# A change to a kernel

A Trainium2 kernel in Tile. Each change is traced through the code before it is run; then its result is given, and at the end why.

## The inputs

From the reference program:

~~~python
D_MODEL = 1024
BATCH = 1
SEQ = 1024
DEPTH = 2
DEC_BATCH = 8
DEC_SEQ = 16
PAST_LEN = 256
CHUNK = 64
N_A_LAYERS = max(1, DEPTH // 2)
N_B_LAYERS = DEPTH - N_A_LAYERS
HEAD_DIM = 64
FOX_HEADS = D_MODEL // HEAD_DIM
SWA_Q_HEADS = D_MODEL // HEAD_DIM
SWA_KV_HEADS = SWA_Q_HEADS // 4
SWA_GROUP = SWA_Q_HEADS // SWA_KV_HEADS
WINDOW = 128
WIN_CHUNKS = WINDOW // CHUNK
Q_BLOCK = 128
D_FF = -(-(8 * D_MODEL) // (3 * 256)) * 256
PLE_DIM = 256
EPS = 1e-6
SCALE = HEAD_DIM ** -0.5
kernel_name = 'yoco_fox_swa_sink_streaming_step'
_drawn_inputs = setup_inputs
def setup_inputs(seed: int = 0) -> dict:
    key = jax.random.key(seed)
    it = iter(jax.random.split(key, 40))
    f32 = jnp.float32
    D = D_MODEL
    def nrm(shape, scale=1.0):
        return jax.random.normal(next(it), shape, f32) * scale
    def gain(shape):
        return 1.0 + 0.02 * nrm(shape)
    swa_buf = min(WINDOW, PAST_LEN)
    return {
        'x_prompt': nrm((BATCH, SEQ, D)),
        'x_sample': nrm((DEC_BATCH, DEC_SEQ, D)),
        'cache_fox_k': nrm((N_A_LAYERS, DEC_BATCH, PAST_LEN, FOX_HEADS, HEAD_DIM)),
        'cache_fox_v': nrm((N_A_LAYERS, DEC_BATCH, PAST_LEN, FOX_HEADS, HEAD_DIM)),
        'cache_fox_logf': jax.nn.log_sigmoid(4.0 + nrm((N_A_LAYERS, DEC_BATCH, PAST_LEN, FOX_HEADS))),
        'cache_swa_k': nrm((DEC_BATCH, swa_buf, SWA_KV_HEADS, HEAD_DIM)),
        'cache_swa_v': nrm((DEC_BATCH, swa_buf, SWA_KV_HEADS, HEAD_DIM)),
        'p_prompt': nrm((DEPTH, BATCH, SEQ, PLE_DIM)),
        'p_sample': nrm((DEPTH, DEC_BATCH, DEC_SEQ, PLE_DIM)),
        'norm_mix_pre': gain((DEPTH, D)),
        'norm_mix_post': gain((DEPTH, D)),
        'norm_ffn_pre': gain((DEPTH, D)),
        'norm_ffn_post': gain((DEPTH, D)),
        'fox_w_in': nrm((N_A_LAYERS, D, 3 * FOX_HEADS * HEAD_DIM + FOX_HEADS), D ** -0.5),
        'fox_b_f': jnp.linspace(1.0, 6.0, FOX_HEADS, dtype=f32)[None, :] + 0.01 * nrm((N_A_LAYERS, FOX_HEADS)),
        'fox_w_out': nrm((N_A_LAYERS, FOX_HEADS * HEAD_DIM, D), (FOX_HEADS * HEAD_DIM) ** -0.5),
        'swa_w_q': nrm((N_B_LAYERS, D, SWA_Q_HEADS * HEAD_DIM), D ** -0.5),
        'swa_sinks': nrm((N_B_LAYERS, SWA_Q_HEADS), 0.5),
        'swa_w_out': nrm((N_B_LAYERS, SWA_Q_HEADS * HEAD_DIM, D), (SWA_Q_HEADS * HEAD_DIM) ** -0.5),
        'kv_norm': gain((D,)),
        'swa_w_kv': nrm((D, 2 * SWA_KV_HEADS * HEAD_DIM), D ** -0.5),
        'ffn_w_gate': nrm((DEPTH, D, D_FF), D ** -0.5),
        'ffn_w_up': nrm((DEPTH, D, D_FF), D ** -0.5),
        'ffn_w_down': nrm((DEPTH, D_FF, D), D_FF ** -0.5),
        'ple_norm': gain((DEPTH, D)),
        'ple_w_gate': nrm((DEPTH, D, D), D ** -0.5),
        'ple_b_gate': nrm((DEPTH, D), 0.02),
        'ple_w_proj': nrm((DEPTH, PLE_DIM, D), PLE_DIM ** -0.5),
    }
def setup_inputs(seed=0):
    import zlib
    import numpy as np
    out = dict(_drawn_inputs(seed))
    spreads = {}
    factors = {'norm_ffn_pre': 2.679,
     'norm_ffn_post': 3.822,
     'swa_sinks': 48.658,
     'kv_norm': 23.084,
     'ple_norm': 200.0,
     'ple_b_gate': 200.0}
    for name, (base, spread) in spreads.items():
        noise = np.random.default_rng([zlib.crc32(name.encode()), seed]).standard_normal(out[name].shape)
        drawn = base * np.exp(spread * noise) if base else spread * noise
        out[name] = __import__('jax').numpy.asarray(drawn.astype(out[name].dtype))
    for name, factor in factors.items():
        out[name] = (out[name] * factor).astype(out[name].dtype)
    return out
~~~

## The kernel

This version passes the check below. Parts that the changes do not touch are left out, as marked.

~~~python
from contextlib import ExitStack
import numpy as np
import concourse.bass as bass
import concourse.tile as tile
from concourse import mybir
from concourse._compat import with_exitstack
F32 = mybir.dt.float32
F32R = mybir.dt.float32r
I32 = mybir.dt.int32
AF = mybir.ActivationFunctionType
ALU = mybir.AluOpType
MULT, ADD, SUB, MIN = ALU.mult, ALU.add, ALU.subtract, ALU.min
P = 128
D = 1024
KT = 8
SEQ = 1024
T = 1152
C = 384
NC3 = 3
H = 16
HD = 64
NB = 8
FFT = 22
BIG = 1e30
EPS = 1e-6
RSQRT_MAGIC = float(0x5F3759DF)
(G_MIX0, G_MIX1, G_POST0, G_POST1, G_FFN0, G_FFN1, G_FPOST0, G_FPOST1,
 G_PLE0, G_PLE1, G_KV, B_PLE0, B_PLE1) = range(13)
@with_exitstack
def tile_kernel(ctx: ExitStack, tc: tile.TileContext, i, o, upto=99):
    nc = tc.nc
    PSUM = bass.MemoryType.PSUM
    cp = ctx.enter_context(tc.tile_pool(name="cp", bufs=1))
    dr = ctx.enter_context(tc.tile_pool(name="dr", bufs=1, space=bass.MemoryType.DRAM))
    wp = ctx.enter_context(tc.tile_pool(name="wp", bufs=6))
    ap_ = ctx.enter_context(tc.tile_pool(name="ap", bufs=9))
    def const(name, shape):
        t = cp.tile(shape, F32, name=name, tag=name)
        nc.sync.dma_start(t, i[name])
        return t
    gains = const("gains", [P, 13, KT])
    ident = const("ident", [P, P])
    ones = cp.tile([P, P], F32, name="ones", tag="ones")
    nc.vector.memset(ones, 1.0)
    q_d = dr.tile([D, T], F32, name="q_d")
    f_d = dr.tile([H, SEQ], F32, name="f_d")
    fs_d = dr.tile([P, 272], F32, name="fs_d")
    pp_d = dr.tile([2, D, T], F32, name="pp_d")
    h_d = dr.tile([D, T], F32, name="h_d")
    q2_d = dr.tile([D, T], F32, name="q2_d")
    xT, yT = i["xT"], o["yT"]
    kT_o, v_o, logf_o = o["kT"], o["v"], o["logf"]
# ... lines 53 to 55 left out
    dmaq = [nc.sync, nc.scalar]
    def act_slot(dt, name):
        return ap_.tile([P, KT, C], dt, name=name, tag="act")
    def round_r(eng, out, in_):
        if eng == "a":
            nc.scalar.copy(out, in_)
        elif eng == "v":
            nc.vector.tensor_copy(out, in_)
        else:
            nc.gpsimd.tensor_scalar(out, in_, 1.0, 1.0, op0=MULT, op1=MULT)
    def low_part(out, x, hi):
        nc.vector.tensor_tensor(out, x, hi.bitcast(F32), SUB)
    class Weights:
        def __init__(self, specs, eng="a", ahead=2, gain=None):
            self.specs, self.eng, self.ahead, self.gain = specs, eng, ahead, gain
            self.done = []
        def load(self, k):
            src, gain = self.specs[k]
            n = src.shape[-1]
            raw = wp.tile([P, 1024], F32, name="wraw", tag="wraw", bufs=2)
# ... lines 76 to 81 left out
            hi = wp.tile([P, 1024], F32R, name="whi", tag="whi")
            lo = wp.tile([P, 1024], F32R, name="wlo", tag="wlo")
# ... lines 84 to 86 left out
        def get(self, k):
            while len(self.done) < min(len(self.specs), k + 1 + self.ahead):
                self.load(len(self.done))
            return self.done[k]
    def units(ap, gain=None):
        return [(ap[u], None if gain is None else (gain[0], *gain[1](u))) for u in range(ap.shape[0])]
    def mm3(ps, w, a, first, last):
        nc.tensor.matmul(ps, w[0], a[0], start=first, stop=False)
        nc.tensor.matmul(ps, w[0], a[1], start=False, stop=False)
        nc.tensor.matmul(ps, w[1], a[0], start=False, stop=last)
    def feat(ps, unit, a, nk=KT):
        hi = unit[0].rearrange("p (k c) -> p k c", c=P)
        lo = unit[1].rearrange("p (k c) -> p k c", c=P)
        for k in range(nk):
            mm3(ps, (hi[:, k, :], lo[:, k, :]), (a[0][:, k, :], a[1][:, k, :]),
                k == 0, k == nk - 1)
    def stats(src):
        acc = tp.tile([P, C], F32, name="acc", tag="acc", bufs=1)
        for k in range(KT):
            if k == 0:
                nc.scalar.activation(acc, src[:, k, :], AF.Square)
                continue
            sq = tp.tile([P, C], F32, name="sq", tag="sq", bufs=2)
            nc.scalar.activation(sq, src[:, k, :], AF.Square)
            nc.vector.tensor_tensor(acc, acc, sq, ADD)
        ps = psst.tile([P, 512], F32, name="pstat", tag="st")
        nc.tensor.matmul(ps[:, :C], ones, acc, start=True, stop=True)
        v = tp.tile([P, C], F32, name="rv", tag="rv", bufs=1)
        t = tp.tile([P, C], F32, name="rt", tag="rt", bufs=1)
        r = tp.tile([P, C], F32, name="rr", tag="rr", bufs=2)
        nc.vector.tensor_scalar(v, ps[:, :C], 1.0 / D, EPS, op0=MULT, op1=ADD)
        nc.vector.tensor_scalar(t.bitcast(I32), v.bitcast(I32), 1, None, op0=ALU.logical_shift_right)
        nc.vector.tensor_scalar(r.bitcast(I32), t.bitcast(I32), -1.0, RSQRT_MAGIC, op0=MULT, op1=ADD)
        for _ in range(3):
            nc.vector.tensor_tensor(t, r, r, MULT)
            nc.vector.scalar_tensor_tensor(t, t, -0.5, v, MULT, MULT)
            nc.vector.scalar_tensor_tensor(r, t, 1.5, r, ADD, MULT)
        return r
    def normed(src, r, g):
        hi, lo = act_slot(F32R, "ahi"), act_slot(F32R, "alo")
        for k in range(KT):
            tmp = tp.tile([P, C], F32, name="tmp", tag="tmp", bufs=2)
            if g is None:
                nc.vector.tensor_tensor(tmp, src[:, k, :], r, MULT)
            else:
                nc.vector.scalar_tensor_tensor(tmp, src[:, k, :], gains[:, g, k:k + 1], r, MULT, MULT)
            round_r("a", hi[:, k, :], tmp)
            low_part(lo[:, k, :], tmp, hi[:, k, :])
        return hi, lo
    def fm(dram, c):
        return dram[:, c * C:(c + 1) * C].rearrange("(k p) t -> p k t", p=P)
    def residual(y, r, g, hsrc, c):
        hv = fm(hsrc, c)
        for k in range(KT):
            st = tp.tile([P, C], F32, name="st", tag="st", bufs=2)
            nc.sync.dma_start(st, hv[:, k, :])
            nc.vector.scalar_tensor_tensor(y[:, k, :], y[:, k, :], gains[:, g, k:k + 1], r, MULT, MULT)
            nc.vector.tensor_tensor(y[:, k, :], y[:, k, :], st, ADD)
    ph = ExitStack()
    tp = ph.enter_context(tc.tile_pool(name="tp1", bufs=1))
    psmm = ph.enter_context(tc.tile_pool(name="mm1", bufs=6, space=PSUM))
    psst = ph.enter_context(tc.tile_pool(name="st1", bufs=2, space=PSUM))
    x0 = []
    for c in range(NC3):
        xt = act_slot(F32, "x")
        for k in range(0, KT, 4):
            dmaq[(k // 4) % 2].dma_start(xt[:, k:k + 4, :], fm(xT, c)[:, k:k + 4, :])
        x0.append(xt)
    for l in range(2):
        praw = ap_.tile([P, 2, T], F32, name="praw", tag="act")
        nc.sync.dma_start(praw, i["pT"][l].rearrange("(k p) t -> p k t", p=P))
        phi = ap_.tile([P, 2, T], F32R, name="phi", tag="act")
        plo = ap_.tile([P, 2, T], F32R, name="plo", tag="act")
        for c in range(NC3):
            cs = slice(c * C, (c + 1) * C)
            round_r("a", phi[:, :, cs], praw[:, :, cs])
            low_part(plo[:, :, cs], praw[:, :, cs], phi[:, :, cs])
        W = Weights(units(i["w_pp"][l]), ahead=0)
        w0, w1 = W.get(0), W.get(1)
        for c in range(NC3):
            cs = slice(c * C, (c + 1) * C)
            for f in range(KT):
                fs = slice(f * P, (f + 1) * P)
                ps = psmm.tile([P, 512], F32, name="ps", tag="mm")
                for k, w in enumerate((w0, w1)):
                    mm3(ps[:, :C], (w[0][:, fs], w[1][:, fs]), (phi[:, k, cs], plo[:, k, cs]),
                        k == 0, k == 1)
                ev = tp.tile([P, C], F32, name="ev", tag="ev", bufs=4)
                nc.scalar.copy(ev, ps[:, :C])
                nc.sync.dma_start(pp_d[l][fs, cs], ev)
        if l == 0:
            a = []
            for c in range(NC3):
                r = stats(x0[c])
                a.append(normed(x0[c], r, G_MIX0))
    bf = tp.tile([P, H], F32, name="bf", tag="bf")
    nc.sync.dma_start(bf, i["b_f"].to_broadcast([P, H]))
    lf = tp.tile([P, 9, H], F32, name="lf", tag="lf")
    Wv = Weights(units(i["w_va"]) + units(i["w_vb"]) + units(i["w_vc"]))
    for piece, (n, col) in enumerate(((272, 0), (384, 256), (384, 640))):
        us = [Wv.get(4 * piece + u) if u < 3 else None for u in range(4)]
        for blk in range(9):
            ahi, alo = a[blk // 3]
            ts = slice((blk % 3) * P, (blk % 3 + 1) * P)
            ps = psmm.tile([P, 512], F32, name="ps", tag="mm")
# ... lines 192 to 199 left out
            ev = tp.tile([P, C], F32, name="ev", tag="ev", bufs=4)
# ... lines 201 to 205 left out
        if piece == 0:
            sh = [P, 9, H]
            m_ = tp.tile(sh, F32, name="lsm", tag="lsm")
            e_ = tp.tile(sh, F32, name="lse", tag="lse")
            s_ = tp.tile(sh, F32, name="lss", tag="lss")
            t_ = tp.tile(sh, F32, name="lst", tag="lst")
            nc.vector.tensor_scalar(m_, lf, 0.0, None, op0=MIN)
            nc.vector.scalar_tensor_tensor(e_, m_, 2.0, lf, MULT, SUB)
            nc.scalar.activation(e_, e_, AF.Exp)
# ... lines 215 to 218 left out
            nc.vector.tensor_scalar(e_, t_, 2.0 / 17, 2.0 / 15, op0=MULT, op1=ADD)
            for n_ in (13, 11, 9, 7, 5, 3, 1):
                nc.vector.tensor_tensor(e_, e_, t_, MULT)
                nc.vector.tensor_scalar(e_, e_, 2.0 / n_, None, op0=ADD)
            nc.vector.tensor_tensor(e_, e_, s_, MULT)
            nc.vector.tensor_tensor(lf, m_, e_, SUB)
            nc.sync.dma_start(logf_o.rearrange("(b p) h -> p b h", p=P), lf)
            tri = wp.tile([P, 1024], F32, name="tri", tag="wraw", bufs=2)
            nc.sync.dma_start(tri, i["tri"])
            fsb = tp.tile([H, SEQ], F32, name="fsb", tag="fsb")
            for half in range(2):
                ps = psmm.tile([P, 512], F32, name="ps", tag="mm")
# ... lines 231 to 238 left out
            clf = tp.tile([P, 2, P], F32, name="clf", tag="clf")
            nc.sync.dma_start(clf, i["clogf"].rearrange("(j p) r -> p j r", p=P))
            bd = tp.tile([P, 8], F32, name="bd", tag="bd")
            nc.sync.dma_start(bd, i["bd"])
            tri16 = tp.tile([P, 16], F32, name="tri16", tag="tri16")
            nc.sync.dma_start(tri16, i["tri16"])
            nlf = tp.tile([P, 8, H], F32, name="nlf", tag="nlf")
            nc.vector.tensor_tensor(nlf, lf[:, 8, :].unsqueeze(1).to_broadcast([P, 8, H]),
                                    bd.unsqueeze(2).to_broadcast([P, 8, H]), MULT)
            ps = psmm.tile([P, 512], F32, name="ps", tag="mm")
# ... lines 249 to 251 left out
            fs = tp.tile([P, 272], F32, name="fs", tag="fs")
# ... lines 253 to 255 left out
    for u in range(16):
        for c in range(NC3):
            ps = psmm.tile([P, 512], F32, name="ps", tag="mm")
            feat(ps[:, :C], Wqk.get(u), a[c])
            ev = tp.tile([P, C], F32, name="ev", tag="ev", bufs=4)
# ... lines 261 to 270 left out
    ph = ExitStack()
    tp = ph.enter_context(tc.tile_pool(name="tp2", bufs=1))
    pS = ph.enter_context(tc.tile_pool(name="pS", bufs=4, space=PSUM))
    pT = ph.enter_context(tc.tile_pool(name="pT", bufs=2, space=PSUM))
    pV = ph.enter_context(tc.tile_pool(name="pV", bufs=2, space=PSUM))
    cmask = tp.tile([P, P], F32, name="cmask", tag="cmask")
    nc.sync.dma_start(cmask, i["cmask"])
    oc = [act_slot(F32, "oc") for _ in range(NC3)]
    def split_dup(src_rows, name):
        raw = wp.tile([P, SEQ], F32, name=name, tag="wraw", bufs=2)
        nc.sync.dma_start(raw[:HD, :], src_rows)
        nc.sync.dma_start(raw[HD:, :], src_rows)
        return raw
    smask = tp.tile([P, 16], F32, name="smask", tag="smask")
    nc.sync.dma_start(smask, i["smask"])
    hm = tp.tile([P, P], F32, name="hm", tag="hm")
    nc.sync.dma_start(hm, i["hm"])
    sel = tp.tile([P, 64], F32, name="sel", tag="sel")
    nc.sync.dma_start(sel, i["sel"])
    qz = []
    for n_ in range(2):
        z = tp.tile([P, KT, 32], F32, name=f"qz{n_}", tag=f"qz{n_}")
# ... lines 293 to 296 left out
    def heads_out(ps, rl, dst):
        om = tp.tile([P, P], F32, name="om", tag="om", bufs=2)
        nc.vector.scalar_tensor_tensor(om, ps, rl, hm, MULT, MULT)
        po = pT.tile([P, 512], F32, name="po", tag="T")
        nc.tensor.matmul(po[:, :64], om, sel, start=True, stop=True)
        nc.scalar.copy(dst, po[:, :64].rearrange("p (k t) -> p k t", t=16))
    def fox_sample(b):
# ... lines 304 to 307 left out
        kn = tp.tile([P, KT, 16], F32, name="kn", tag="kn", bufs=2)
        nc.sync.dma_start(kn, ksv[:, :, bt])
        vn = tp.tile([16, D], F32, name="vn", tag="vn", bufs=1)
        nc.sync.dma_start(vn, v_o[SEQ + b * 16:SEQ + (b + 1) * 16, :])
        for g in range(2):
            kc = wp.tile([P, 4, 256], F32, name="kc", tag="whi")
            nc.sync.dma_start(kc, i["ckT"][b, g * 512:(g + 1) * 512, :].rearrange("(k p) t -> p k t", p=P))
            vc = wp.tile([P, 2, 512], F32, name="vc", tag="wlo")
            nc.sync.dma_start(vc, i["cv"][b, :, g * 512:(g + 1) * 512].rearrange("(j p) c -> p j c", p=P))
            fr = tp.tile([P, 272], F32, name="fr", tag="fr", bufs=2)
# ... lines 318 to 321 left out
            ps = pS.tile([P, 512], F32, name="sS", tag="S")
# ... lines 323 to 330 left out
            mn = tp.tile([P, 1], F32, name="smn", tag="smn", bufs=2)
            l = tp.tile([P, 1], F32, name="sl", tag="sl", bufs=2)
# ... lines 333 to 336 left out
            pt = pT.tile([P, 512], F32, name="sT", tag="T")
# ... lines 338 to 340 left out
            pts = tp.tile([P, 384], F32, name="pts", tag="pts", bufs=2)
            nc.vector.tensor_copy(pts[:, :256], pt[:, :256])
            nc.scalar.copy(pts[:16, 256:384], pt[:16, 256:384])
            pv = pV.tile([P, 512], F32, name="sV", tag="V")
            for j in range(3):
                for pr in range(4):
# ... lines 347 to 350 left out
                    else:
                        nc.tensor.matmul(pv[rows, :P], pts[:16, 256 + pr * 32:256 + (pr + 1) * 32],
                                         vn[:, (g * 4 + pr) * P:(g * 4 + pr + 1) * P], start=False, stop=True)
            heads_out(pv[:, :P], l, oc[2][:, g * 4:g * 4 + 4, 256 + b * 16:256 + (b + 1) * 16])
    for hp in range(8):
        vp = wp.tile([P, NB, P], F32, name="vp", tag="wlo")
        nc.sync.dma_start(vp, v_o[:SEQ, hp * P:(hp + 1) * P].rearrange("(j p) c -> p j c", p=P))
        st, FB, FD = [], [], []
        for e in range(2):
            h = 2 * hp + e
            rows = slice(h * HD, (h + 1) * HD)
            s = ap_.tile([P, 3, SEQ], F32R, name="qk", tag="act")
# ... lines 363 to 369 left out
            fb = tp.tile([P, SEQ], F32, name="FB", tag="FB", bufs=2)
            nc.sync.dma_start(fb, f_d[h:h + 1, :].to_broadcast([P, SEQ]))
            fd = tp.tile([P, NB, P], F32, name="FD", tag="FD", bufs=2)
# ... lines 373 to 376 left out
        for m in range(4):
            PT = []
            for e in range(2):
                s = st[e]
                pt_sb = ap_.tile([P, 8, 256], F32, name="PT", tag="act")
                PT.append(pt_sb)
                for qi in range(2):
                    qb = 2 * m + qi
                    nk = (qb + 1) * P
                    tt = tp.tile([P, SEQ], F32, name="tt", tag="tt", bufs=2)
                    mn = None
                    for k0 in range(0, nk, 512):
                        w = min(512, nk - k0)
                        ps = pS.tile([P, 512], F32, name="S", tag="S")
# ... lines 391 to 401 left out
                        for (c0, cw, bias) in pieces:
                            mo = tp.tile([P, 1], F32, name="mn", tag="mn", bufs=8)
# ... lines 404 to 407 left out
                    l = tp.tile([P, 1], F32, name="l", tag="l", bufs=4)
# ... lines 409 to 411 left out
                    for j0 in range(0, qb + 1, 4):
                        nj = min(4, qb + 1 - j0)
                        pt = pT.tile([P, 512], F32, name="pT", tag="T")
                        for j in range(nj):
                            nc.tensor.transpose(pt[:, j * P:(j + 1) * P], tt[:, (j0 + j) * P:(j0 + j + 1) * P], ident)
                        dst = pt_sb[:, j0:j0 + nj, qi * P:(qi + 1) * P]
# ... lines 418 to 422 left out
            pv = pV.tile([P, 512], F32, name="pV", tag="V")
            nj = 2 * m + 2
            for j in range(nj):
                q0 = P if j == nj - 1 else 0
                for e in range(2):
                    nc.tensor.matmul(pv[e * HD:(e + 1) * HD, q0:256], vp[:, j, e * HD:(e + 1) * HD],
                                     PT[e][:, j, q0:], start=j == 0, stop=j == nj - 1)
# ... lines 430 to 441 left out
    def layer_tail(l, oc):
        nonlocal tp, psmm, psst
        ph = ExitStack()
        tp = ph.enter_context(tc.tile_pool(name=f"tpt{l}", bufs=1))
        psmm = ph.enter_context(tc.tile_pool(name=f"mmt{l}", bufs=6, space=PSUM))
        psst = ph.enter_context(tc.tile_pool(name=f"stt{l}", bufs=2, space=PSUM))
        hprev = xT if l == 0 else h_d
        lag = 2
        def split_o(c):
            hi, lo = act_slot(F32R, "ohi"), act_slot(F32R, "olo")
            for k in range(KT):
                round_r("a", hi[:, k, :], oc[c][:, k, :])
                low_part(lo[:, k, :], oc[c][:, k, :], hi[:, k, :])
            return hi, lo
        def skewed(W, body):
            for s_ in range(KT + lag * (NC3 - 1)):
                for c in range(NC3):
                    f = s_ - c * lag
                    if 0 <= f < KT:
                        body(f, c, W.get(f))
# ... lines 462 to 464 left out
        def out_body(f, c, w):
            if mix[c] is None:
                mix[c] = act_slot(F32, "mix")
            ps = psmm.tile([P, 512], F32, name="ps", tag="mm")
            feat(ps[:, :C], w, oa[c])
            nc.scalar.copy(mix[c][:, f, :], ps[:, :C])
            if f == KT - 1:
                r = stats(mix[c])
                residual(mix[c], r, G_POST0 + l, hprev, c)
                nc.sync.dma_start(fm(h_d, c), mix[c])
                r = stats(mix[c])
                a[c] = normed(mix[c], r, G_FFN0 + l)
        skewed(Weights(units(i["w_out"][l]), ahead=1), out_body)
# ... lines 478 to 482 left out
        W = Weights(specs, ahead=1)
        NG = FFT // 2
        y = [None] * NC3
        b = [None] * NC3
        for g in range(NG):
            u0 = 6 * g
            hid = {}
            def gu(fi, c):
                wg, wu = W.get(u0 + 2 * fi), W.get(u0 + 2 * fi + 1)
                pg = psmm.tile([P, 512], F32, name="pg", tag="mm")
                feat(pg[:, :C], wg, a[c])
                sil = tp.tile([P, C], F32, name="sil", tag="sq", bufs=2)
                nc.scalar.activation(sil, pg[:, :C], AF.Silu)
                pu = psmm.tile([P, 512], F32, name="pu", tag="mm")
                feat(pu[:, :C], wu, a[c])
                hf = tp.tile([P, C], F32, name="hf", tag="tmp", bufs=2)
                nc.vector.tensor_tensor(hf, sil, pu[:, :C], MULT)
                hi = tp.tile([P, C], F32R, name="hhi", tag="hhi", bufs=6)
                lo = tp.tile([P, C], F32R, name="hlo", tag="hlo", bufs=6)
                round_r("a", hi, hf)
                low_part(lo, hf, hi)
                hid[fi, c] = (hi, lo)
            def down(c):
                if g == 0:
                    y[c] = act_slot(F32, "y")
                wd = [W.get(u0 + 4), W.get(u0 + 5)]
                for f in range(KT):
                    fs = slice(f * P, (f + 1) * P)
                    ps = psmm.tile([P, 512], F32, name="pd", tag="mm")
                    for fi in range(2):
                        mm3(ps[:, :C], (wd[fi][0][:, fs], wd[fi][1][:, fs]), hid[fi, c], fi == 0, fi == 1)
                    if g == 0:
                        nc.scalar.copy(y[c][:, f, :], ps[:, :C])
                    else:
                        nc.vector.tensor_tensor(y[c][:, f, :], y[c][:, f, :], ps[:, :C], ADD)
# ... lines 518 to 533 left out
        def ple_body(f, c, w):
            fs, cs = slice(f * P, (f + 1) * P), slice(c * C, (c + 1) * C)
            pp = tp.tile([P, C], F32, name="pp", tag="hhi", bufs=6)
            nc.sync.dma_start(pp, pp_d[l][fs, cs])
            ps = psmm.tile([P, 512], F32, name="ps", tag="mm")
            feat(ps[:, :C], w, b[c])
            gt = tp.tile([P, C], F32, name="gt", tag="hlo", bufs=6)
            nc.scalar.activation(gt, ps[:, :C], AF.Sigmoid, bias=gains[:, B_PLE0 + l, f:f + 1])
            nc.vector.tensor_tensor(gt, gt, pp, MULT)
            nc.vector.tensor_tensor(y[c][:, f, :], y[c][:, f, :], gt, ADD)
            if l == 1:
                nc.sync.dma_start(yT[fs, cs], y[c][:, f, :])
            elif f == KT - 1:
                nc.sync.dma_start(fm(h_d, c), y[c])
                if upto >= 4:
                    r = stats(y[c])
                    a2.append(normed(y[c], r, None))
        a2 = []
        skewed(Weights(units(i["w_pg"][l]), ahead=1), ple_body)
        return ph, a2
    ph, a = layer_tail(0, oc)
# ... lines 555 to 563 left out
    W = Weights(spec, ahead=2)
    Ks = [ap_.tile([P, 4, 2, C], F32R, name="Ks", tag="act") for _ in range(NC3)]
    for c in range(NC3):
        cs = slice(c * C, (c + 1) * C)
        for u in range(2):
            ps = psmm.tile([P, 512], F32, name="ps", tag="mm")
            feat(ps[:, :C], W.get(u), a[c])
            ev = tp.tile([P, C], F32, name="ev", tag="hhi", bufs=6)
            nc.scalar.copy(ev, ps[:, :C])
            nc.sync.dma_start(skT_o[u * P:(u + 1) * P, cs], ev)
            for e in range(2):
                kd = tp.tile([P, C], F32, name="kd", tag="hlo", bufs=6)
# ... lines 576 to 581 left out
        for blk in range(3):
            ts = slice(blk * P, (blk + 1) * P)
            ps = psmm.tile([P, 512], F32, name="ps", tag="mm")
# ... lines 585 to 590 left out
            ev = tp.tile([P, C], F32, name="ev", tag="hhi", bufs=6)
            nc.scalar.copy(ev[:, :256], ps[:, :256])
            nc.sync.dma_start(sv_o[c * C + blk * P:c * C + (blk + 1) * P, :], ev[:, :256])
    for u in range(KT):
        for c in range(NC3):
            ps = psmm.tile([P, 512], F32, name="ps", tag="mm")
            feat(ps[:, :C], W.get(4 + u), a[c])
            ev = tp.tile([P, C], F32, name="ev", tag="hhi", bufs=6)
# ... lines 599 to 601 left out
    ph = ExitStack()
    tp = ph.enter_context(tc.tile_pool(name="tp8", bufs=1))
    pS = ph.enter_context(tc.tile_pool(name="pS8", bufs=4, space=PSUM))
    pT = ph.enter_context(tc.tile_pool(name="pT8", bufs=2, space=PSUM))
    pV = ph.enter_context(tc.tile_pool(name="pV8", bufs=2, space=PSUM))
    sk = tp.tile([P, H], F32, name="sk", tag="sk")
    nc.sync.dma_start(sk, i["sinks"].to_broadcast([P, H]))
    nsk = tp.tile([P, H], F32, name="nsk", tag="nsk")
    nc.vector.tensor_scalar(nsk, sk, -1.0, None, op0=MULT)
    skr = tp.tile([P, 2], F32, name="skr", tag="skr")
    nc.sync.dma_start(skr, i["sink_rows"])
    nskr = tp.tile([P, 2], F32, name="nskr", tag="nskr")
    nc.vector.tensor_scalar(nskr, skr, -1.0, None, op0=MULT)
    hm = tp.tile([P, P], F32, name="hm", tag="hm")
    nc.sync.dma_start(hm, i["hm"])
    sel = tp.tile([P, 64], F32, name="sel", tag="sel")
    nc.sync.dma_start(sel, i["sel"])
    sab = tp.tile([P, 2, 144], F32, name="sab", tag="sab")
    nc.sync.dma_start(sab, i["sab"].rearrange("u p k -> p u k"))
    Vs = ap_.tile([P, NB, 256], F32, name="Vs", tag="act")
    nc.sync.dma_start(Vs, sv_o[:SEQ, :].rearrange("(j p) c -> p j c", p=P))
    oc = [act_slot(F32, "oc") for _ in range(NC3)]
    def softmax_sink(tt, w, mn, sink_col):
        l = tp.tile([P, 1], F32, name="l", tag="l", bufs=6)
        es = tp.tile([P, 1], F32, name="es", tag="es", bufs=6)
        nc.scalar.activation(tt, tt, AF.Exp, bias=mn, scale=-1.0, accum_out=l)
        nc.scalar.activation(es, sink_col, AF.Exp, bias=mn, scale=1.0)
        nc.vector.tensor_tensor(l, l, es, ADD)
        nc.vector.reciprocal(l, l)
        return l
    for c in range(NC3):
        blocks = [n for n in range(3 * c, 3 * c + 3) if n < NB]
        for u in range(2):
            Qs = ap_.tile([P, 8, C], F32R, name="Qs", tag="act")
            AB = []
            for e in range(2):
                ab = tp.tile([P, 4, 256], F32, name="ab", tag="ab", bufs=2)
                nc.sync.dma_start(ab, i["ab"][2 * u + e].rearrange("g p k -> p g k"))
                AB.append(ab)
                for g0 in range(0, 4, 2):
                    raw = wp.tile([P, 2, C], F32, name="q2raw", tag="wraw", bufs=2)
# ... lines 643 to 649 left out
            for n in blocks:
                nw = P if n == 0 else 256
                PT = []
                qo = (n % 3) * P
                for e in range(2):
                    kv = 2 * u + e
                    pt_sb = tp.tile([P, 2, 512], F32, name="PT", tag="PT", bufs=3)
                    PT.append(pt_sb)
                    for g in range(4):
                        hd = 4 * kv + g
                        lq = Qs[:, e * 4 + g, qo:qo + P]
                        ps = pS.tile([P, 512], F32, name="S", tag="S")
                        tt = tp.tile([P, 256], F32, name="tt", tag="tt", bufs=4)
# ... lines 663 to 679 left out
                        for (p0, w, t0, a0) in cols:
                            mo = tp.tile([P, 1], F32, name="mn", tag="mn", bufs=8)
# ... lines 682 to 687 left out
                        pt = pT.tile([P, 512], F32, name="pT", tag="T")
# ... lines 689 to 696 left out
                pv = pV.tile([P, 512], F32, name="pV", tag="V")
# ... lines 698 to 705 left out
    for n_ in range(2):
        z = tp.tile([P, 2, 4, 32], F32, name=f"qz{n_}", tag=f"qz{n_}")
# ... lines 708 to 711 left out
    for b in range(8):
# ... lines 713 to 717 left out
        kc = tp.tile([P, 2, 144], F32, name="kc", tag="kc", bufs=2)
        nc.sync.dma_start(kc[:, :, :128], i["sckT"][b].rearrange("(u p) t -> p u t", p=P))
        nc.sync.dma_start(kc[:, :, 128:], k2v[:, :, bt])
        vc = tp.tile([P, 256], F32, name="vc", tag="vc", bufs=2)
        nc.sync.dma_start(vc, i["scvf"][b])
        vn = tp.tile([16, 256], F32, name="vn", tag="vn", bufs=2)
        nc.sync.dma_start(vn, sv_o[SEQ + b * 16:SEQ + (b + 1) * 16, :])
        for u in range(2):
            ps = pS.tile([P, 512], F32, name="sS", tag="S")
            nc.tensor.matmul(ps[:, :144], z[:, u].rearrange("p g t -> p (g t)"), kc[:, u, :], start=True, stop=True)
            mn = tp.tile([P, 1], F32, name="mn", tag="mn", bufs=8)
            tt = tp.tile([P, 256], F32, name="tt", tag="tt", bufs=4)
# ... lines 730 to 732 left out
            pt = pT.tile([P, 512], F32, name="sT", tag="T")
            nc.tensor.transpose(pt[:, :P], tt[:, :P], ident)
            nc.tensor.transpose(pt[:16, P:256], tt[:, P:144], ident)
            pts = tp.tile([P, 256], F32, name="pts", tag="pts", bufs=2)
            nc.vector.tensor_copy(pts[:, :P], pt[:, :P])
            nc.scalar.copy(pts[:16, P:256], pt[:16, P:256])
            pv = pV.tile([P, 512], F32, name="sV", tag="V")
# ... lines 740 to 747 left out
    ph, _ = layer_tail(1, oc)
    ph.close()
_OUTS = {
# ... lines 751 to 753 left out
def _by_out(w):
    k, f = w.shape
    return w.reshape(k // P, P, f // P, P).transpose(2, 1, 0, 3).reshape(f // P, P, k)
def _by_k(w, nk):
    k, n = w.shape
    return w.reshape(k // (P * nk), nk, P, n).transpose(0, 2, 1, 3).reshape(k // (P * nk), P, nk * n)
def _layout(x):
# ... lines 761 to 799 left out
    r["cmask"] = np.where(n[None, :] <= n[:, None], 0, BIG).astype(f)
# ... lines 801 to 812 left out
    g_, e_, t_ = n // 32, n // 16 % 2, n % 16
# ... lines 814 to 829 left out
    return tuple(np.ascontiguousarray(x) for x in out)
def kernel(**inputs):
# ... lines 832 to 836 left out
    for name, a in laid.items():
        arrays[f"in_{name}"] = a
        ii[name] = nc.dram_tensor(f"in_{name}", a.shape, mybir.dt.from_np(a.dtype), kind="ExternalInput").ap()
    for name, shape in _OUTS.items():
        oo[name] = nc.dram_tensor(f"out_{name}", shape, F32, kind="ExternalOutput").ap()
# ... lines 842 to 846 left out
~~~

## The check

Each version is built for the chip and then run in the instruction-level simulator with its race detector on. The run must end, and the outputs must be finite and agree with the reference within bounds. A version can fail by a data race, a semaphore race, a deadlock, NaN or inf, wrong values, a read of memory that it has not written, or a refusal by the build. The simulator fills memory that was never written with NaN and refuses most reads of bytes that still belong to an earlier tile. Tile gives a tile its slot at its first write; tiles of one tag take their slots in the order in which the code first writes them, while other ready work may be reordered; a deadlock over slots is found when the kernel is built.

## Change 1, to the kernel above

~~~diff
--- before.py
+++ after.py
@@ -24,6 +24,8 @@
 BIG = 1e30
 EPS = 1e-6
 RSQRT_MAGIC = float(0x5F3759DF)
+ROUND_MAGIC = 12582912.0
+HP = 1000
 (G_MIX0, G_MIX1, G_POST0, G_POST1, G_FFN0, G_FFN1, G_FPOST0, G_FPOST1,
  G_PLE0, G_PLE1, G_KV, B_PLE0, B_PLE1) = range(13)
 @with_exitstack
@@ -42,6 +44,7 @@
     ident = const("ident", [P, P])
     ones = cp.tile([P, P], F32, name="ones", tag="ones")
     nc.vector.memset(ones, 1.0)
+    row32 = const("row32", [P, 3, P])
     q_d = dr.tile([D, T], F32, name="q_d")
     f_d = dr.tile([H, SEQ], F32, name="f_d")
     fs_d = dr.tile([P, 272], F32, name="fs_d")
@@ -109,18 +112,27 @@
             sq = tp.tile([P, C], F32, name="sq", tag="sq", bufs=2)
             nc.scalar.activation(sq, src[:, k, :], AF.Square)
             nc.vector.tensor_tensor(acc, acc, sq, ADD)
+        R3 = 3 * 32
         ps = psst.tile([P, 512], F32, name="pstat", tag="st")
-        nc.tensor.matmul(ps[:, :C], ones, acc, start=True, stop=True)
-        v = tp.tile([P, C], F32, name="rv", tag="rv", bufs=1)
-        t = tp.tile([P, C], F32, name="rt", tag="rt", bufs=1)
+        for j in range(3):
+            nc.tensor.matmul(ps[32 * j:32 * j + 32, :P], ones[:, :32], acc[:, j * P:(j + 1) * P],
+                             start=True, stop=True)
+        v = tp.tile([R3, P], F32, name="rv", tag="rv", bufs=2)
+        t = tp.tile([R3, P], F32, name="rt", tag="rt", bufs=2)
+        y = tp.tile([R3, P], F32, name="ry", tag="ry", bufs=2)
+        nc.vector.tensor_scalar(v, ps[:R3, :P], 1.0 / D, EPS, op0=MULT, op1=ADD)
+        nc.vector.tensor_scalar(t.bitcast(I32), v.bitcast(I32), 1, None, op0=ALU.logical_shift_right)
+        nc.vector.tensor_scalar(y.bitcast(I32), t.bitcast(I32), -1.0, RSQRT_MAGIC, op0=MULT, op1=ADD)
+        for _ in range(3):
+            nc.vector.tensor_tensor(t, y, y, MULT)
+            nc.vector.scalar_tensor_tensor(t, t, -0.5, v, MULT, MULT)
+            nc.vector.scalar_tensor_tensor(y, t, 1.5, y, ADD, MULT)
+        pr = psst.tile([P, 512], F32, name="prms", tag="st")
+        for j in range(3):
+            nc.tensor.matmul(pr[:, j * P:(j + 1) * P], row32[:R3, j, :], y,
+                             start=j == 0, stop=j == 2)
         r = tp.tile([P, C], F32, name="rr", tag="rr", bufs=2)
-        nc.vector.tensor_scalar(v, ps[:, :C], 1.0 / D, EPS, op0=MULT, op1=ADD)
-        nc.vector.tensor_scalar(t.bitcast(I32), v.bitcast(I32), 1, None, op0=ALU.logical_shift_right)
-        nc.vector.tensor_scalar(r.bitcast(I32), t.bitcast(I32), -1.0, RSQRT_MAGIC, op0=MULT, op1=ADD)
-        for _ in range(3):
-            nc.vector.tensor_tensor(t, r, r, MULT)
-            nc.vector.scalar_tensor_tensor(t, t, -0.5, v, MULT, MULT)
-            nc.vector.scalar_tensor_tensor(r, t, 1.5, r, ADD, MULT)
+        nc.scalar.copy(r, pr[:, :C])
         return r
     def normed(src, r, g):
         hi, lo = act_slot(F32R, "ahi"), act_slot(F32R, "alo")
@@ -133,6 +145,17 @@
             round_r("a", hi[:, k, :], tmp)
             low_part(lo[:, k, :], tmp, hi[:, k, :])
         return hi, lo
+    def exp_neg(out, z, n, r):
+        nc.vector.tensor_scalar(z, z, -87.0, None, op0=ALU.max)
+        nc.vector.tensor_scalar(n, z, 1.4426950408889634, ROUND_MAGIC, op0=MULT, op1=ADD)
+        nc.vector.tensor_scalar(n, n, ROUND_MAGIC, None, op0=SUB)
+        nc.vector.scalar_tensor_tensor(r, n, -0.693359375, z, MULT, ADD)
+        nc.vector.scalar_tensor_tensor(r, n, 2.12194440e-4, r, MULT, ADD)
+        nc.vector.tensor_scalar(out, r, 1.0 / 5040, None, op0=MULT)
+        for c_ in (720, 120, 24, 6, 2, 1):
+            nc.vector.scalar_tensor_tensor(out, out, 1.0 / c_, r, ADD, MULT)
+        nc.vector.tensor_scalar(n.bitcast(I32), n, 127.0, float(2 ** 23), op0=ADD, op1=MULT)
+        nc.vector.scalar_tensor_tensor(out, out, 1.0, n, ADD, MULT)
     def fm(dram, c):
         return dram[:, c * C:(c + 1) * C].rearrange("(k p) t -> p k t", p=P)
     def residual(y, r, g, hsrc, c):
@@ -146,39 +169,45 @@
     tp = ph.enter_context(tc.tile_pool(name="tp1", bufs=1))
     psmm = ph.enter_context(tc.tile_pool(name="mm1", bufs=6, space=PSUM))
     psst = ph.enter_context(tc.tile_pool(name="st1", bufs=2, space=PSUM))
-    x0 = []
-    for c in range(NC3):
-        xt = act_slot(F32, "x")
-        for k in range(0, KT, 4):
-            dmaq[(k // 4) % 2].dma_start(xt[:, k:k + 4, :], fm(xT, c)[:, k:k + 4, :])
-        x0.append(xt)
-    for l in range(2):
+    def ple_load(l):
         praw = ap_.tile([P, 2, T], F32, name="praw", tag="act")
-        nc.sync.dma_start(praw, i["pT"][l].rearrange("(k p) t -> p k t", p=P))
-        phi = ap_.tile([P, 2, T], F32R, name="phi", tag="act")
-        plo = ap_.tile([P, 2, T], F32R, name="plo", tag="act")
         for c in range(NC3):
             cs = slice(c * C, (c + 1) * C)
-            round_r("a", phi[:, :, cs], praw[:, :, cs])
-            low_part(plo[:, :, cs], praw[:, :, cs], phi[:, :, cs])
+            nc.sync.dma_start(praw[:, :, cs], i["pT"][l][:, cs].rearrange("(k p) t -> p k t", p=P))
         W = Weights(units(i["w_pp"][l]), ahead=0)
-        w0, w1 = W.get(0), W.get(1)
-        for c in range(NC3):
-            cs = slice(c * C, (c + 1) * C)
-            for f in range(KT):
-                fs = slice(f * P, (f + 1) * P)
-                ps = psmm.tile([P, 512], F32, name="ps", tag="mm")
-                for k, w in enumerate((w0, w1)):
-                    mm3(ps[:, :C], (w[0][:, fs], w[1][:, fs]), (phi[:, k, cs], plo[:, k, cs]),
-                        k == 0, k == 1)
-                ev = tp.tile([P, C], F32, name="ev", tag="ev", bufs=4)
-                nc.scalar.copy(ev, ps[:, :C])
-                nc.sync.dma_start(pp_d[l][fs, cs], ev)
-        if l == 0:
-            a = []
-            for c in range(NC3):
-                r = stats(x0[c])
-                a.append(normed(x0[c], r, G_MIX0))
+        return praw, (W.get(0), W.get(1))
+    def x_load(c):
+        xt = act_slot(F32, "x")
+        for k in range(0, KT, 2):
+            dmaq[(k // 2) % 2].dma_start(xt[:, k:k + 2, :], fm(xT, c)[:, k:k + 2, :])
+        return xt
+    def ple_project(l, pw, c):
+        praw, w2 = pw
+        cs = slice(c * C, (c + 1) * C)
+        phl = tp.tile([P, 2, 2, C], F32R, name="phl", tag="phl")
+        round_r("a", phl[:, 0], praw[:, :, cs])
+        low_part(phl[:, 1], praw[:, :, cs], phl[:, 0])
+        for f in range(KT):
+            fs = slice(f * P, (f + 1) * P)
+            ps = psmm.tile([P, 512], F32, name="ps", tag="mm")
+            for k, w in enumerate(w2):
+                mm3(ps[:, :C], (w[0][:, fs], w[1][:, fs]), (phl[:, 0, k], phl[:, 1, k]),
+                    k == 0, k == 1)
+            ev = tp.tile([P, C], F32, name="ev", tag="ev", bufs=4)
+            nc.scalar.copy(ev, ps[:, :C])
+            nc.sync.dma_start(pp_d[l][fs, cs], ev)
+    a = [None] * NC3
+    pw = ple_load(0)
+    x0 = [x_load(c) for c in range(NC3)]
+    ple_project(0, pw, 0)
+    a[0] = normed(x0[0], stats(x0[0]), G_MIX0)
+    ple_project(0, pw, 1)
+    ple_project(0, pw, 2)
+    a[1] = normed(x0[1], stats(x0[1]), G_MIX0)
+    pw = ple_load(1)
+    for c in range(NC3):
+        ple_project(1, pw, c)
+    a[2] = normed(x0[2], stats(x0[2]), G_MIX0)
     bf = tp.tile([P, H], F32, name="bf", tag="bf")
     nc.sync.dma_start(bf, i["b_f"].to_broadcast([P, H]))
     lf = tp.tile([P, 9, H], F32, name="lf", tag="lf")
@@ -211,19 +240,18 @@
             t_ = tp.tile(sh, F32, name="lst", tag="lst")
             nc.vector.tensor_scalar(m_, lf, 0.0, None, op0=MIN)
             nc.vector.scalar_tensor_tensor(e_, m_, 2.0, lf, MULT, SUB)
-            nc.scalar.activation(e_, e_, AF.Exp)
+            exp_neg(e_, e_, s_, t_)
             nc.vector.tensor_scalar(s_, e_, 2.0, None, op0=ADD)
             nc.vector.reciprocal(s_, s_)
             nc.vector.tensor_tensor(s_, s_, e_, MULT)
             nc.vector.tensor_tensor(t_, s_, s_, MULT)
-            nc.vector.tensor_scalar(e_, t_, 2.0 / 17, 2.0 / 15, op0=MULT, op1=ADD)
-            for n_ in (13, 11, 9, 7, 5, 3, 1):
-                nc.vector.tensor_tensor(e_, e_, t_, MULT)
-                nc.vector.tensor_scalar(e_, e_, 2.0 / n_, None, op0=ADD)
-            nc.vector.tensor_tensor(e_, e_, s_, MULT)
+            nc.vector.tensor_scalar(e_, t_, 2.0 / 17, None, op0=MULT)
+            for n_ in (15, 13, 11, 9, 7, 5, 3):
+                nc.vector.scalar_tensor_tensor(e_, e_, 2.0 / n_, t_, ADD, MULT)
+            nc.vector.scalar_tensor_tensor(e_, e_, 2.0, s_, ADD, MULT)
             nc.vector.tensor_tensor(lf, m_, e_, SUB)
             nc.sync.dma_start(logf_o.rearrange("(b p) h -> p b h", p=P), lf)
-            tri = wp.tile([P, 1024], F32, name="tri", tag="wraw", bufs=2)
+            tri = tp.tile([P, 1024], F32, name="tri", tag="tri")
             nc.sync.dma_start(tri, i["tri"])
             fsb = tp.tile([H, SEQ], F32, name="fsb", tag="fsb")
             for half in range(2):
@@ -270,9 +298,9 @@
         return
     ph = ExitStack()
     tp = ph.enter_context(tc.tile_pool(name="tp2", bufs=1))
-    pS = ph.enter_context(tc.tile_pool(name="pS", bufs=4, space=PSUM))
+    pS = ph.enter_context(tc.tile_pool(name="pS", bufs=5, space=PSUM))
     pT = ph.enter_context(tc.tile_pool(name="pT", bufs=2, space=PSUM))
-    pV = ph.enter_context(tc.tile_pool(name="pV", bufs=2, space=PSUM))
+    pV = ph.enter_context(tc.tile_pool(name="pV", bufs=1, space=PSUM))
     cmask = tp.tile([P, P], F32, name="cmask", tag="cmask")
     nc.sync.dma_start(cmask, i["cmask"])
     oc = [act_slot(F32, "oc") for _ in range(NC3)]
@@ -307,12 +335,12 @@
         nc.sync.dma_start(z[HD:, :, 16:32], qsv[HD:, :, bt])
         kn = tp.tile([P, KT, 16], F32, name="kn", tag="kn", bufs=2)
         nc.sync.dma_start(kn, ksv[:, :, bt])
-        vn = tp.tile([16, D], F32, name="vn", tag="vn", bufs=1)
-        nc.sync.dma_start(vn, v_o[SEQ + b * 16:SEQ + (b + 1) * 16, :])
         for g in range(2):
-            kc = wp.tile([P, 4, 256], F32, name="kc", tag="whi")
+            vn = tp.tile([16, 512], F32, name="vn", tag="vn", bufs=1)
+            nc.sync.dma_start(vn, v_o[SEQ + b * 16:SEQ + (b + 1) * 16, g * 512:(g + 1) * 512])
+            kc = tp.tile([P, 4, 256], F32, name="kc", tag="kc", bufs=1)
             nc.sync.dma_start(kc, i["ckT"][b, g * 512:(g + 1) * 512, :].rearrange("(k p) t -> p k t", p=P))
-            vc = wp.tile([P, 2, 512], F32, name="vc", tag="wlo")
+            vc = tp.tile([P, 2, 512], F32, name="vc", tag="vc", bufs=1)
             nc.sync.dma_start(vc, i["cv"][b, :, g * 512:(g + 1) * 512].rearrange("(j p) c -> p j c", p=P))
             fr = tp.tile([P, 272], F32, name="fr", tag="fr", bufs=2)
             r0 = b * H + g * 8
@@ -350,10 +378,11 @@
                                          vc[:, j, pr * P:(pr + 1) * P], start=j == 0, stop=False)
                     else:
                         nc.tensor.matmul(pv[rows, :P], pts[:16, 256 + pr * 32:256 + (pr + 1) * 32],
-                                         vn[:, (g * 4 + pr) * P:(g * 4 + pr + 1) * P], start=False, stop=True)
+                                         vn[:, pr * P:(pr + 1) * P], start=False, stop=True)
             heads_out(pv[:, :P], l, oc[2][:, g * 4:g * 4 + 4, 256 + b * 16:256 + (b + 1) * 16])
-    for hp in range(8):
-        vp = wp.tile([P, NB, P], F32, name="vp", tag="wlo")
+    def prep(hp):
+        aux = ap_.tile([P, 3, SEQ], F32, name="aux", tag="act")
+        vp = aux[:, 2, :].rearrange("p (j c) -> p j c", c=P)
         nc.sync.dma_start(vp, v_o[:SEQ, hp * P:(hp + 1) * P].rearrange("(j p) c -> p j c", p=P))
         st, FB, FD = [], [], []
         for e in range(2):
@@ -367,23 +396,29 @@
             round_r("p", s[:, 1, :], raw)
             low_part(s[:, 2, :], raw, s[:, 1, :])
             st.append(s)
-            fb = tp.tile([P, SEQ], F32, name="FB", tag="FB", bufs=2)
+            fb = tp.tile([P, SEQ], F32, name="FB", tag="FB", bufs=4)
             nc.sync.dma_start(fb, f_d[h:h + 1, :].to_broadcast([P, SEQ]))
-            fd = tp.tile([P, NB, P], F32, name="FD", tag="FD", bufs=2)
+            fd = aux[:, e, :].rearrange("p (j k) -> p j k", k=P)
             nc.gpsimd.tensor_tensor(fd, fb.rearrange("p (j k) -> p j k", k=P),
                                     cmask.unsqueeze(1).to_broadcast([P, NB, P]), ADD)
             FB.append(fb)
             FD.append(fd)
+        return vp, st, FB, FD
+    nxt = prep(0)
+    for hp in range(8):
+        vp, st, FB, FD = nxt
+        if hp < 7:
+            nxt = prep(hp + 1)
         for m in range(4):
             PT = []
             for e in range(2):
                 s = st[e]
-                pt_sb = ap_.tile([P, 8, 256], F32, name="PT", tag="act")
+                pt_sb = [wp.tile([P, 4, 256], F32, name="PT", tag="wlo") for _ in range(1 + m // 2)]
                 PT.append(pt_sb)
                 for qi in range(2):
                     qb = 2 * m + qi
                     nk = (qb + 1) * P
-                    tt = tp.tile([P, SEQ], F32, name="tt", tag="tt", bufs=2)
+                    tt = wp.tile([P, SEQ], F32, name="tt", tag="whi")
                     mn = None
                     for k0 in range(0, nk, 512):
                         w = min(512, nk - k0)
@@ -414,7 +449,7 @@
                         pt = pT.tile([P, 512], F32, name="pT", tag="T")
                         for j in range(nj):
                             nc.tensor.transpose(pt[:, j * P:(j + 1) * P], tt[:, (j0 + j) * P:(j0 + j + 1) * P], ident)
-                        dst = pt_sb[:, j0:j0 + nj, qi * P:(qi + 1) * P]
+                        dst = pt_sb[j0 // 4][:, :nj, qi * P:(qi + 1) * P]
                         src = pt[:, :nj * P].rearrange("p (j q) -> p j q", q=P)
                         if (j0 // 4 + qb) % 2:
                             nc.vector.tensor_copy(dst, src)
@@ -426,7 +461,7 @@
                 q0 = P if j == nj - 1 else 0
                 for e in range(2):
                     nc.tensor.matmul(pv[e * HD:(e + 1) * HD, q0:256], vp[:, j, e * HD:(e + 1) * HD],
-                                     PT[e][:, j, q0:], start=j == 0, stop=j == nj - 1)
+                                     PT[e][j // 4][:, j % 4, q0:], start=j == 0, stop=j == nj - 1)
             t0 = m * 256
             while t0 < (m + 1) * 256:
                 c = t0 // C
@@ -446,35 +481,35 @@
         psmm = ph.enter_context(tc.tile_pool(name=f"mmt{l}", bufs=6, space=PSUM))
         psst = ph.enter_context(tc.tile_pool(name=f"stt{l}", bufs=2, space=PSUM))
         hprev = xT if l == 0 else h_d
-        lag = 2
         def split_o(c):
             hi, lo = act_slot(F32R, "ohi"), act_slot(F32R, "olo")
             for k in range(KT):
                 round_r("a", hi[:, k, :], oc[c][:, k, :])
                 low_part(lo[:, k, :], oc[c][:, k, :], hi[:, k, :])
             return hi, lo
-        def skewed(W, body):
-            for s_ in range(KT + lag * (NC3 - 1)):
-                for c in range(NC3):
-                    f = s_ - c * lag
-                    if 0 <= f < KT:
-                        body(f, c, W.get(f))
+        def serpentine(ws, body):
+            order = list(range(KT)) + [1, 0] + [6, 7]
+            W = Weights([(ws[f], None) for f in order], ahead=1)
+            at = [list(range(KT)), [9, 8] + list(range(2, KT)), [9, 8, 2, 3, 4, 5, 10, 11]]
+            for c in range(NC3):
+                for f in (range(KT) if c != 1 else reversed(range(KT))):
+                    body(f, c, W.get(at[c][f]), (f == KT - 1) if c != 1 else (f == 0))
         oa = [split_o(c) for c in range(NC3)]
         mix = [None] * NC3
         a = [None] * NC3
-        def out_body(f, c, w):
+        def out_body(f, c, w, last):
             if mix[c] is None:
                 mix[c] = act_slot(F32, "mix")
             ps = psmm.tile([P, 512], F32, name="ps", tag="mm")
             feat(ps[:, :C], w, oa[c])
             nc.scalar.copy(mix[c][:, f, :], ps[:, :C])
-            if f == KT - 1:
+            if last:
                 r = stats(mix[c])
                 residual(mix[c], r, G_POST0 + l, hprev, c)
                 nc.sync.dma_start(fm(h_d, c), mix[c])
                 r = stats(mix[c])
                 a[c] = normed(mix[c], r, G_FFN0 + l)
-        skewed(Weights(units(i["w_out"][l]), ahead=1), out_body)
+        serpentine(i["w_out"][l], out_body)
         specs = []
         for g in range(FFT // 2):
             for f in (2 * g, 2 * g + 1):
@@ -491,16 +526,18 @@
                 wg, wu = W.get(u0 + 2 * fi), W.get(u0 + 2 * fi + 1)
                 pg = psmm.tile([P, 512], F32, name="pg", tag="mm")
                 feat(pg[:, :C], wg, a[c])
-                sil = tp.tile([P, C], F32, name="sil", tag="sq", bufs=2)
-                nc.scalar.activation(sil, pg[:, :C], AF.Silu)
+                sil = tp.tile([P, C], F32, name="sil", tag="sil", bufs=2)
+                with tc.high_priority(offset=HP):
+                    nc.scalar.activation(sil, pg[:, :C], AF.Silu)
                 pu = psmm.tile([P, 512], F32, name="pu", tag="mm")
                 feat(pu[:, :C], wu, a[c])
-                hf = tp.tile([P, C], F32, name="hf", tag="tmp", bufs=2)
-                nc.vector.tensor_tensor(hf, sil, pu[:, :C], MULT)
+                hf = tp.tile([P, C], F32, name="hf", tag="hf", bufs=2)
                 hi = tp.tile([P, C], F32R, name="hhi", tag="hhi", bufs=6)
                 lo = tp.tile([P, C], F32R, name="hlo", tag="hlo", bufs=6)
-                round_r("a", hi, hf)
-                low_part(lo, hf, hi)
+                with tc.high_priority(offset=HP):
+                    nc.vector.tensor_tensor(hf, sil, pu[:, :C], MULT)
+                    round_r("a", hi, hf)
+                    low_part(lo, hf, hi)
                 hid[fi, c] = (hi, lo)
             def down(c):
                 if g == 0:
@@ -514,7 +551,8 @@
                     if g == 0:
                         nc.scalar.copy(y[c][:, f, :], ps[:, :C])
                     else:
-                        nc.vector.tensor_tensor(y[c][:, f, :], y[c][:, f, :], ps[:, :C], ADD)
+                        with tc.high_priority(offset=HP):
+                            nc.vector.tensor_tensor(y[c][:, f, :], y[c][:, f, :], ps[:, :C], ADD)
             if g == NG - 1:
                 for c in range(NC3):
                     gu(0, c)
@@ -531,7 +569,7 @@
                     gu(fi, c)
                 for c in range(NC3):
                     down(c)
-        def ple_body(f, c, w):
+        def ple_body(f, c, w, last):
             fs, cs = slice(f * P, (f + 1) * P), slice(c * C, (c + 1) * C)
             pp = tp.tile([P, C], F32, name="pp", tag="hhi", bufs=6)
             nc.sync.dma_start(pp, pp_d[l][fs, cs])
@@ -543,13 +581,13 @@
             nc.vector.tensor_tensor(y[c][:, f, :], y[c][:, f, :], gt, ADD)
             if l == 1:
                 nc.sync.dma_start(yT[fs, cs], y[c][:, f, :])
-            elif f == KT - 1:
+            elif last:
                 nc.sync.dma_start(fm(h_d, c), y[c])
                 if upto >= 4:
                     r = stats(y[c])
                     a2.append(normed(y[c], r, None))
         a2 = []
-        skewed(Weights(units(i["w_pg"][l]), ahead=1), ple_body)
+        serpentine(i["w_pg"][l], ple_body)
         return ph, a2
     ph, a = layer_tail(0, oc)
     if upto < 4:
@@ -797,6 +835,7 @@
     f = np.float32
     r["ident"] = np.eye(P, dtype=f)
     n = np.arange(P)
+    r["row32"] = np.repeat((n[:, None] == 32 * np.arange(3)[None, :])[:, :, None], P, axis=2).astype(f)
     r["cmask"] = np.where(n[None, :] <= n[:, None], 0, BIG).astype(f)
     r["tri"] = (n[:, None] <= np.arange(SEQ)[None, :]).astype(f)
     r["smask"] = np.where(np.arange(16)[None, :] <= (n % 16)[:, None], 0, BIG).astype(f)
~~~

### Trace

1. Hunks in order.
- Constants `ROUND_MAGIC`, `HP`; const tile `row32` [128,3,128] in `cp`, filled from `_layout`.
- `stats`: three matmuls into `ps[32j:32j+32, :128]`, Newton steps on [96,128] tiles `rv/rt/ry`, three matmuls into `pr` (tag "st").
- `exp_neg` replaces the Exp activation; the log series is regrouped.
- Phase 1 is reordered on tag "act" (9 slots); new tile `phl`; `tri` moves to `tp1`.
- PSUM pools `pS/pT/pV` become 5/2/1; `kc`, `vc` move to `tp2`.
- `prep(hp)` runs one trip ahead: `aux` on "act", `FB` bufs=4; `PT` on "wlo", `tt` on "whi".
- `serpentine` replaces `skewed`; new tags "sil", "hf"; `tc.high_priority` blocks.
- Partly left out: `load`, `fox_sample`, `layer_tail`, `_layout`, `kernel`; their unseen lines are not assumed.

2. `stats`. Matmul j has lhsT `ones[:, :32]` (K=128, M=32) and writes quadrant j, 128 columns, `start=True`. The Trainium skill, "PSUM — Partial Sum Buffer", states that groups in different quadrants of one bank are independent, and that column tiles may share a bank. All three start at SBUF partition 0, so they are one row tile. `ps[:R3, :P]` is exactly what was written. `row32[p, j, :]` is 1 where p = 32j, so `row32[:96, j, :]` copies row 32j of `y` to all 128 partitions. In `pr`, j=0 clears the bank's bits on all four quadrants; j=1 and j=2 write disjoint columns with clear bits and overwrite. Column j·128+t gets the value of token j·128+t, as before. `ps` and `pr` take the two "st" slots, and `ps` is released by the `v` line.

3. `exp_neg(e_, e_, s_, t_)`: `out` and `z` alias. `z` is last read in `r = n*-0.693359375 + z`, before `out = r/5040`. `s_` and `t_` are first written there. Horner yields exp(r)−1, and the last line gives (out+1)·n. `(n+127)*2^23` with n ≥ −126 is exact in fp32 and, written as I32, is the bit pattern of 2^n. The input `2*min(lf,0) − lf` equals −|lf|. The regrouped series ends in (2 + 2t/3 + … + 2t^8/17)·s, the same polynomial.

4. Phase 1, tag "act". praw0, x0..x2 take 4; `a[0]` makes 6 and frees x0 (5); praw0 is freed after the third projection (4); `a[1]` makes 6, frees x1 (5); praw1 6; `a[2]` at most 8. Nine suffice. `phl` has one slot, and its readers are all in the same call.

5. PSUM in phase 2: 5+2+1 = 8 banks. In `fox_sample`, `heads_out` reads `pv` into `om` and allocates `po` from `pT`, so one `pV` slot is released without needing a second. `vn[:, pr*P:…]` with pr ≤ 3 stays in 512 columns, offset by the `g*512` in its DMA.

6. `prep`, tag "act": `oc` 3, current `aux` + 2 `qk` 3, next 3, total 9. `PT` left that tag, so the current trip needs no further slot, and `prep(hp+2)` only waits on trip hp. `FB`: 2+2 = 4. "wlo" at m=3: 2 tiles × 2 heads = 4 of 6. At m=2, qb=4, j0=4 writes `pt_sb[1][:, :1, 0:128]`; qb=5 writes `[:, :2, 128:256]`. The PV loop reads j=4 over all 256 columns and j=5 from `q0=128`, both written.

7. SBUF per partition. Shared pools: `ap` 9×12288 = 110592; `wp` (2+6+6)×4096 = 57344; `cp` 416+512+512+1536 = 2976; sum 170912. Against about 212992 usable, about 42000 remain. `tp2`: FB 16384, kc 4096, vc 4096, vn 2048, pts 3072, fr 2176, qz 2048, om 1024, kn 1024, masks about 1350, small tiles about 500, total near 37800; tiles in omitted lines are unknown. `tp1`: acc 1536, sq 3072, rv/rt/ry 3072, rr 3072, tmp 3072, phl 6144, ev 6144, tri 4096, fsb 4096, lf family 2880, clf 1024, fs 1088, nlf 512, rest about 200, total near 40000. `tpt`: 13824 + sil 3072 + hf 3072 + hhi/hlo 18432 = 38400, plus `st` 3072 = 41472, which leaves a few hundred bytes. The printed tiles fit, narrowly.

8. `serpentine`, weight slots. `order` = [0..7, 1, 0, 6, 7], units 0..11; "whi" and "wlo" have 6 slots each, one per unit. `get(k)` loads through k+1.
- c=0: f=0..7 uses units 0..7; `get(7)` loads unit 8.
- c=1: f=7..2 uses units 7..2; f=1 uses `at[1][1]` = 8; f=0 uses `at[1][0]` = 9.
- c=2: `at[2]` = [9,8,2,3,4,5,10,11].
The contents match: unit 9 is ws[0], 8 is ws[1], 10 and 11 are ws[6], ws[7].

9. Do the lifetimes fit six slots? Units 0 and 1 are read only in c=0. Units 2..5 are read last in c=2; units 6 and 7 last in c=1 at f=6, f=7. Units 6 and 7 take the slots of 0 and 1, so 2..7 fill all six. Unit 8 is written in code before `body(7, 0)`, but its slot comes at its first write, and it waits for unit 7, freed by c=1 f=7, which needs only resident units. Unit 9 takes unit 6's slot. Unit 10, loaded at `get(9)`, waits: live are 2,3,4,5,8,9; unit 9 is freed at c=2 f=0, which needs nothing later. Unit 11 takes unit 8's slot. Each wait is met by work that needs no later weight tile.

10. Can that work be held by another tag? "mm" tiles are first written in code order, and the bodies before c=2 f=0 need units up to 9 only. "wraw" of unit 10 holds a slot while waiting; unit 11's raw takes the other, and no earlier body needs one. The FFN weights follow in tag order. On "act": `oc` 3 plus `oa` 6 are at most 9, each `oc` freed by its split; then oa 6, `mix[0]` 7, `a[0]` at most 9, with `oa[0]` freed after c=0 f=7. c=1: oa1, oa2, a0 are 6, mix 7, a1 at most 9. c=2 likewise: oa2, a0, a1 6, mix 7, `oa[2]` freed before `a[2]`. In `ple_body`: y 3 + b 6 = 9, and `a2[c]` fits once the slots of `b[c]` are freed at its last f. `last` fires at f=0 for c=1, its final trip, and `a2.append` keeps c order.

11. FFN: `sil`, `hf` get own tags, each written before its read. The Trainium skill does not say what `tc.high_priority` does; the dataflow is unchanged.

12. Weighing. No printed line gives a certain fault. The riskiest access is the load of unit 8, and later unit 10, with all six weight slots live; it is closed by `reversed(range(KT))`, which frees units 7 and 6 first, and by `at[2]` starting with 9, 8. Next is the margin of a few hundred bytes in `tpt`. The version is expected to pass, with a slot deadlock or lack of space as the remaining risks.

Verdict before the run: it passes the check (chance of passing: 62 in 100).

### Result

The version passed the check.

## Why change 1 passed

A near version failed with a data race:

~~~text
PsumBankConflict: PSUM bank conflict (core 0): PE WRITE(prms_404) and the earlier PE WRITE(prms_404) both use PSUM bank 7, partitions 0-31, and nothing orders them: the earlier instruction is PE instruction #148 and engine PE is only synchronized with PE instructions through #111. PSUM collision: two Tensor Engine matmuls from different row tiles (stationary operands at SBUF partitions 0 and 32, tiling mode 32x128) write the same PSUM bank quadrant (partitions 0-127 and 0-127) without ordering. The PE array runs different row tiles of one tiling mode concurrently; on trn2 this is NRT error 1004 (PSUM_COLLISION) at 4 or more fp32 columns per matmul and silently wrong sums at 1-2 columns.
[cut]
~~~

From that version to this one (the hunks that bear on the fault; 9 others are left out):

~~~diff
--- before.py
+++ after.py
@@ -45,5 +45,5 @@
     ones = cp.tile([P, P], F32, name="ones", tag="ones")
     nc.vector.memset(ones, 1.0)
-    row32 = const("row32", [P, P])
+    row32 = const("row32", [P, 3, P])
     q_d = dr.tile([D, T], F32, name="q_d")
     f_d = dr.tile([H, SEQ], F32, name="f_d")
@@ -130,5 +130,5 @@
         pr = psst.tile([P, 512], F32, name="prms", tag="st")
         for j in range(3):
-            nc.tensor.matmul(pr[:, j * P:(j + 1) * P], row32[32 * j:32 * j + 32, :], y[32 * j:32 * j + 32, :],
+            nc.tensor.matmul(pr[:, j * P:(j + 1) * P], row32[:R3, j, :], y,
                              start=j == 0, stop=j == 2)
         r = tp.tile([P, C], F32, name="rr", tag="rr", bufs=2)
~~~

The weak point was the broadcast in `stats`: three matmuls write one tile, `pr` ("prms"), and so one PSUM bank.

The near version used `row32[32 * j:32 * j + 32, :]` and `y[32 * j:32 * j + 32, :]`, so trips j=0, 1, 2 started at SBUF partitions 0, 32 and 64. The message names two PE writes to `prms_404` in bank 7, with "stationary operands at SBUF partitions 0 and 32": trips j=0 and j=1.

The rule comes from the message and from the Trainium skill, "PSUM — Partial Sum Buffer", which agree: two TensorE writes from different row tiles of one tiling mode into one bank quadrant collide unless software orders them, even on disjoint columns.

The passing line is `nc.tensor.matmul(pr[:, j * P:(j + 1) * P], row32[:R3, j, :], y,`. Both operands span partitions 0 to 95 and start at 0 on every trip, so the three matmuls share one row tile. The selection moved into the data: `row32` is now `[P, 3, P]`, equal to 1 only where the partition is 32j, so output column block j receives row 32j of `y`. Only j=0 has `start`; the other trips overwrite columns whose bits are clear. The pass is a simulator result; the chip was not run.

The trace in hindsight. Step 2 covered the deciding lines, but it stated the row-tile argument only for the matmuls into `ps`; for `pr` it checked values and bits, not start partitions. Step 12 ranked the weight slots as riskiest and missed `pr`.

Step 7's count of the printed `tp1` tiles holds: "lf family 2880" is right, and "rest about 200" is a slight overcount of `bf` and `bd` 96 plus `tri16` 64, 160.

Step 7 rested on an approximate 212992 limit and on unprinted tiles; steps 5, 6 and 10 rested on left-out lines. The pass settles the slot-deadlock and space doubts of step 12 for the build.

To carry over. When several matmuls write one PSUM tile, compare the SBUF start partitions of their operands on each trip: different starts mean different row tiles, which in one tiling mode may not write the same bank quadrant unordered, even on disjoint columns.
